# A change to a kernel

A Trainium2 kernel in Tile for eight cores. Each change is traced through the code before it is run; then its result is given, and at the end why.

## The inputs

From the reference program:

~~~python
D_MODEL = 1024
BATCH = 1
SEQ = 512
DEPTH = 1
S5_WIDTH = 512
S5_GROUP = 16
S5_GROUPS = S5_WIDTH // S5_GROUP
S5_STATE = 64
S5_DT_MIN = 1e-3
S5_DT_MAX = 1e-1
DA_HEADS = 4
DA_HEAD_DIM = 64
DA_V_DIM = 2 * DA_HEAD_DIM
DA_QK_WIDTH = DA_HEADS * 2 * DA_HEAD_DIM
DA_V_WIDTH = DA_HEADS * DA_V_DIM
DA_SUBLN_EPS = 1e-5
Q_BLOCK = 128
RW_HEAD = 64
RW_WIDTH = 512
RW_HEADS = RW_WIDTH // RW_HEAD
RW_DECAY_LORA = 32
RW_A_LORA = 32
RW_V_LORA = 32
RW_G_LORA = 96
RW_LN_EPS = 64e-5
RW_SHIFT_WIDTH = 3 * RW_WIDTH + RW_DECAY_LORA + RW_A_LORA + RW_G_LORA
N_BRANCH = 3
BRANCH_WIDTH = 512
IN_S5_END = S5_WIDTH
IN_Q_END = IN_S5_END + DA_QK_WIDTH
IN_K_END = IN_Q_END + DA_QK_WIDTH
IN_V_END = IN_K_END + DA_V_WIDTH
IN_RW_END = IN_V_END + RW_SHIFT_WIDTH
N_IN = IN_RW_END + N_BRANCH * D_MODEL
RW_R_END = RW_WIDTH
RW_K_END = 2 * RW_WIDTH
RW_V_END = 3 * RW_WIDTH
RW_W_END = RW_V_END + RW_DECAY_LORA
RW_A_END = RW_W_END + RW_A_LORA
NORM_EPS = 1e-6
~~~

The reference program's inputs, by name, type and shape, before any split over the cores:

~~~text
x: bfloat16 [1, 512, 1024]
norm1_g: bfloat16 [1, 1024]
w_in: bfloat16 [1, 1024, 6816]
s5_lambda_re: bfloat16 [1, 32, 64]
s5_lambda_im: bfloat16 [1, 32, 64]
s5_log_dt: bfloat16 [1, 32]
s5_b_re: bfloat16 [1, 32, 64, 16]
s5_b_im: bfloat16 [1, 32, 64, 16]
s5_c_re: bfloat16 [1, 32, 16, 64]
s5_c_im: bfloat16 [1, 32, 16, 64]
s5_d: bfloat16 [1, 512]
s5_w_glu: bfloat16 [1, 512, 512]
da_q_gain: bfloat16 [1, 2, 64]
da_k_gain: bfloat16 [1, 2, 64]
da_lambda: bfloat16 [1, 4, 64]
da_subln_g: bfloat16 [1, 128]
rw_mu: bfloat16 [1, 1696]
rw_w0: bfloat16 [1, 512]
rw_w2: bfloat16 [1, 32, 512]
rw_a0: bfloat16 [1, 512]
rw_a2: bfloat16 [1, 32, 512]
rw_g2: bfloat16 [1, 96, 512]
rw_k_k: bfloat16 [1, 512]
rw_k_a: bfloat16 [1, 512]
rw_r_k: bfloat16 [1, 8, 64]
rw_ln_g: bfloat16 [1, 512]
rw_ln_b: bfloat16 [1, 512]
rw_v0: bfloat16 [0, 512]
rw_v1: bfloat16 [0, 512, 32]
rw_v2: bfloat16 [0, 32, 512]
w_branch: bfloat16 [1, 3, 512, 1024]
w_out: bfloat16 [1, 1024, 1024]
norm2_g: bfloat16 [1, 1024]
w_ffn_in: bfloat16 [1, 1024, 5632]
w_ffn_out: bfloat16 [1, 2816, 1024]
~~~

## The kernel

This version passes the check below. Parts that the changes do not touch are left out, as marked.

~~~python
import contextlib
import itertools
import math
import re
import numpy as np
import ml_dtypes
import concourse.bass as bass
from concourse import mybir
BF = mybir.dt.bfloat16
F = mybir.dt.float32
I32 = mybir.dt.int32
AF = mybir.ActivationFunctionType
ALU = mybir.AluOpType
AX = mybir.AxisListType
A8 = ("core_a", "core_b", "hbm")
GROUPS = [list(range(8))]
def input_shard_spec():
    return {
        "s5_lambda_re": (None, A8, None),
        "s5_lambda_im": (None, A8, None),
        "s5_log_dt": (None, A8),
        "s5_b_re": (None, A8, None, None),
# ... lines 23 to 39 left out
def _consts():
    i = np.arange(128)[:, None]
    j = np.arange(128)[None, :]
    same = (i // 64) == (j // 64)
    cols = {}
    cols["ident"] = (i == j)
    cols["blk"] = same
    cols["blkc"] = (i == j) - same / 64.0
    cols["mean128"] = np.full((128, 1), 1 / 128.0)
    cols["pair"] = (i % 64) == (j % 64)
    up = same & (i < j)
    upi = same & (i <= j)
    cols["mask4"] = np.concatenate([up, upi, up, upi], 1)
    for s in (1, 2, 4, 8, 16, 32):
        m = ((i // (2 * s)) == (j // (2 * s))) & ((i // s) % 2 == 1) & ((j // s) % 2 == 0)
        cols["low%d" % s] = m
    cols["up1"] = cols["low1"].T
    cols["blk2"] = (i // 64) == np.arange(2)[None, :]
    rst = np.ones((128, 256))
    rst[:, ::64] = 0.0
    cols["rst"] = rst
    off = {}
    ii = np.arange(128)[:, None]
    for n_ in ("E1",):
        e1 = np.zeros((128, 4, 240))
        for g in range(4):
            for c in range(16):
                e1[16 * g + c, g, 112 + c] = 1
        cols["E1"] = e1.reshape(128, -1)
    rr = np.zeros((128, 8, 112))
    for t in range(8):
        for c in range(16):
            rr[16 * t + c, t, 48 + c] = 1
    cols["RR"] = rr.reshape(128, -1)
    cols["J"] = (ii % 16 == j % 16) & (ii // 16 == 7 - j // 16)
    cols["nv"] = np.broadcast_to(np.concatenate([np.arange(9), 8 * np.arange(1, 65)])[None, :], (128, 73))
    mats = []
    n = 0
    for k, v in cols.items():
        v = np.asarray(v, np.float32)
        off[k] = (n, v.shape[1])
        n += v.shape[1]
        mats.append(v)
    tab = np.concatenate(mats, 1).astype(ml_dtypes.bfloat16)
    kk = np.arange(256)[None, :]
    qi = np.arange(128)[:, None]
    lo_t = np.where(kk <= qi, 0.0, -1e30)
    hi_t = np.where(kk <= 128 + qi, 0.0, -1e30)
    one, zero = np.ones((128, 1)), np.zeros((128, 1))
    am = np.stack([np.concatenate(v, 1) for v in ((lo_t, hi_t, one, zero), (hi_t, lo_t, zero, one))], 0).astype(ml_dtypes.bfloat16)
    return tab, off, am
_ORDER = (
    "R42WR4B5RBRBRB2RB2RBRBR3BRBR6BRBR3BR3BR5B4RBR25WR8BARBRARBR2AR2AR2AR3AWA2B3ARAR3AWA13B4ABAR2BR2ABABARBABABRAB2"
    "RBAB2RB2A10RBAR4ARARBARAR2ABR3BRBARARBRABRABRA33RBAR2AB2A10B10R3B5ARB3RBAB2R2WARABRB2AB3A21RA5RA4WAR3A2RARARAR"
    "B3RB3A2B4RBWB26ABAR4B5AB2RB9R2ARBAWARA2B6RB7AB3R2ABA5R4BR4B15RB9RBRBRB2R12BRARBR5BR7B2R4BRBABRB3ABR7B8RAR4ABAR"
    "BR7BR5BA3RA2BR7ABAR5B3AB24RB11R7B27R2B2R3BABRBA4R3ABR4B2ABR5BRBAR7B9AR5BRBAR7BR6BR11BR5BR27BR5BR6BR5BR2BR4B3RB"
    "R2BRABAR2BRAB2R3BA3R2ABRAR5A3RBR4BRBRBRBRBRBRBRBRBR3BA7B5ARB2A5BAB25A5R2"
)
def _merge(streams, order):
    for key, n in re.findall(r"([A-Z])(\d*)", order):
        for _ in range(int(n or 1)):
            next(streams[key], None)
    for g in streams.values():
        for _ in g:
            pass
def kernel(tc, ins, outs):
    nc = tc.nc
    V, S, PE, P = nc.vector, nc.scalar, nc.tensor, nc.gpsimd
    SP = nc.sync
    tab, off, am = _consts()
    tab_d = nc.inline_tensor(tab, name="ctab")
    am_d = nc.inline_tensor(am, name="amask")
    with (
        tc.sbuf_pool(name="c", bufs=1) as cp,
        tc.sbuf_pool(name="w", bufs=2) as wp,
        tc.psum_pool(name="psr", bufs=4) as pr_,
        tc.psum_pool(name="psb", bufs=1) as pb_,
        tc.psum_pool(name="psa", bufs=3) as pa_,
        contextlib.ExitStack() as es,
    ):
        def T(shape, dt=BF, name=None, tag=None):
            return cp.tile(shape, dt, name=name, tag=tag or name)
        def PS(shape, dt=F):
            return pr_.tile(shape, dt, name="ps", tag="ps")
        def PB(shape, dt=F):
            return pb_.tile(shape, dt, name="pb", tag="pb")
        def PA(shape, dt=F):
            return pa_.tile(shape, dt, name="pa", tag="pa")
        ncol = tab.shape[1]
        ct = T([128, ncol], BF, "ct")
        def C(name, n=None):
            o, w = off[name]
            return ct[:, o:o + (n or w)]
        ctr = itertools.count()
        def rsq(y, x):
            t = T([128, 8], F, "nt%d" % next(ctr))
            n = x.shape[1]
            V.tensor_scalar(out=y.bitcast(I32), in0=x.bitcast(I32), scalar1=-0.5, scalar2=float(0x5F3759DF), op0=ALU.mult, op1=ALU.add)
            yield
            for _ in range(2):
                V.tensor_tensor(out=t[:, 0:n], in0=y, in1=y, op=ALU.mult)
                yield
                V.scalar_tensor_tensor(out=t[:, 0:n], in0=t[:, 0:n], scalar=-0.5, in1=x, op0=ALU.mult, op1=ALU.mult)
                yield
                V.scalar_tensor_tensor(out=y, in0=t[:, 0:n], scalar=1.5, in1=y, op0=ALU.add, op1=ALU.mult)
                yield
        def now(gen):
            for _ in gen:
                pass
        xs = []
        xin = ins["x"][0].rearrange("(t p) d -> t p d", p=128)
        for t in range(4):
            x_t = T([128, 1024], BF, "x%d" % t)
            (SP if t < 2 else S).dma_start(out=x_t[:], in_=xin[t])
            xs.append(x_t)
        S.dma_start(out=ct[:, 0:128], in_=tab_d[:, 0:128])
        pid_pe = PE.partition_id()
        pid = SP.partition_id()
        prg = T([8, 128], BF, "prg")
        S.dma_start(out=prg[:], in_=ins["norm1_g"][0].rearrange("(k p) -> k p", p=128))
# ... lines 160 to 162 left out
        S.dma_start(out=ct[:, off["nv"][0]:], in_=tab_d[:, off["nv"][0]:])
        ldt = T([128, 4], BF, "ldt")
        P.dma_start(out=ldt[:], in_=ins["s5_log_dt"][0:1, :].to_broadcast([128, 4]))
        P.dma_start(out=prB[0:2, :], in_=ins["s5_lambda_re"][0].rearrange("(s g) p -> s (g p)", s=2))
        P.dma_start(out=prB[2:4, :], in_=ins["s5_lambda_im"][0].rearrange("(s g) p -> s (g p)", s=2))
# ... lines 168 to 171 left out
        RW = 2048
        def loadw(name, start, n):
            t_ = T([128, 8, n], BF, name)
            SP.dma_start(out=t_[:], in_=wi[:, :, bass.ds(start, n)] if not isinstance(start, int) else wi[:, :, start:start + n])
            return t_
# ... lines 177 to 181 left out
        xT = T([128, 8, 514], BF, "xT")
        rsB = T([128, 514], F, "rsB")
        Bz = T([128, 2, 2, 240], BF, "Bz")
        Bp = T([128, 4, 2, 64], BF, "Bp")
        Kp = T([128, 4, 2, 64], BF, "Kp")
# ... lines 187 to 189 left out
        def row2(eng, tile_, r, ap):
            eng.dma_start(out=tile_[r:r + 1, :].rearrange("o (d c) -> o d c", d=2), in_=ap.unsqueeze(1).to_broadcast([1, 2, 64]))
        def setrow(tile_, names):
            for i, n in enumerate(names):
                prow[n] = (tile_, i)
# ... lines 195 to 200 left out
        wlo = loadw("wlo", RW + 1536, 160)
        wk = loadw("wk", RW + 512 + pid * 64, 64)
        wr = loadw("wr", RW + pid * 64, 64)
        wv = loadw("wv", RW + 1024 + pid * 64, 64)
        SP.dma_start(out=ct[:, 128:off["E1"][0]], in_=tab_d[:, 128:off["E1"][0]])
# ... lines 206 to 212 left out
        P.dma_start(out=prA[4:5, 0:96], in_=mu[0:1, 1600:1696])
# ... lines 214 to 217 left out
        P.dma_start(out=g2w[:], in_=ins["rw_g2"][0])
# ... lines 219 to 221 left out
        SP.dma_start(out=br_[:], in_=ins["s5_b_re"][0].rearrange("(s g) p c -> (g p) s c", s=2))
        SP.dma_start(out=bi_[:], in_=ins["s5_b_im"][0].rearrange("(s g) p c -> (g p) s c", s=2))
# ... lines 224 to 227 left out
        SP.dma_start(out=ct[:, off["E1"][0]:off["nv"][0]], in_=tab_d[:, off["E1"][0]:off["nv"][0]])
        wkk = loadw("wkk", 1024 + head * 128, 128)
        wq = loadw("wq", 512 + head * 128, 128)
        wvv = loadw("wvv", 1536 + head * 128, 128)
        amk = T([128, 514], BF, "amk")
        SP.dma_start(out=amk[:], in_=am_d[bass.ds(par, 1), :, :].rearrange("o p k -> p (o k)"))
        SP.dma_start(out=prC[0:1, :], in_=ins["da_q_gain"][0:1].rearrange("o a b -> o (a b)"))
        SP.dma_start(out=prC[1:2, :], in_=ins["da_k_gain"][0:1].rearrange("o a b -> o (a b)"))
        SP.dma_start(out=prC[2:3, :], in_=ins["da_subln_g"][0:1, :])
        SP.dma_start(out=prC[3:7, :].rearrange("g (q c) -> g q c", q=8), in_=ins["s5_d"][0].rearrange("(g c) -> g c", g=4).unsqueeze(1).to_broadcast([4, 8, 16]))
        lvB = T([128, 4, 64], BF, "lvB")
        SP.dma_start(out=lvB[:].rearrange("p a b -> p (a b)"), in_=ins["da_lambda"].rearrange("o a b -> o (a b)").to_broadcast([128, 256]))
        wglu = T([128, 8, 64], BF, "wglu")
        wbA = T([128, 8, 128], BF, "wbA")
        wbB = T([128, 4, 128], BF, "wbB")
        wbC = T([128, 8, 128], BF, "wbC")
        for h in range(2):
            SP.dma_start(out=wglu[64 * h:64 * h + 64], in_=ins["s5_w_glu"][0].rearrange("(r c) m -> c r m", c=64))
        wg = [loadw("wg%d" % n, 3744 + n * 1024 + pid * 128, 128) for n in range(3)]
        for h in range(2):
            SP.dma_start(out=wbA[64 * h:64 * h + 64], in_=ins["w_branch"][0, 0].rearrange("(r c) m -> c r m", c=64))
            SP.dma_start(out=wbC[64 * h:64 * h + 64], in_=ins["w_branch"][0, 2].rearrange("(r c) m -> c r m", c=64))
        SP.dma_start(out=wbB[:], in_=ins["w_branch"][0, 1].rearrange("(r c) m -> c r m", c=128))
        wo = T([128, 8, 1024], BF, "wo")
        SP.dma_start(out=wo[:], in_=ins["w_out"][0].rearrange("(r c) m -> c r m", c=128))
        xr = T([128, 512], BF, "xr")
        g2B = T([128, 512], BF, "g2B")
        for h in range(2):
            SP.dma_start(out=xr[64 * h:64 * h + 64, :], in_=ins["x"][0, bass.ds(pid * 64, 64), 512 * h:512 * h + 512])
            SP.dma_start(out=g2B[64 * h:64 * h + 64, :], in_=ins["norm2_g"][0:1, 512 * h:512 * h + 512].to_broadcast([64, 512]))
        wfg = T([128, 8, 352], BF, "wfg")
        wfu = T([128, 8, 352], BF, "wfu")
        wfi = ins["w_ffn_in"][0].rearrange("(k p) c -> p k c", p=128)
        SP.dma_start(out=wfg[:], in_=wfi[:, :, bass.ds(pid * 352, 352)])
        SP.dma_start(out=wfu[:], in_=wfi[:, :, bass.ds(pid * 352 + 2816, 352)])
        yga, yaa, yba, yca = (T([128, 8, 256], BF, n) for n in ("yga", "yaa", "yba", "yca"))
        ma = T([128, 8, 64], BF, "ma")
        AG = "R p f -> S p R f"
        def bcast(cc, i, dst, src, **kw):
            n = cc.remote_dma_broadcast_einops(dst, src, remote_sem=cc.sems[i], **kw)
            cc.wait_inc(cc.sems[i], n, acquire=[dst])
        cc1 = es.enter_context(tc.collective(replica_groups=GROUPS, shared_outs=[yga[:], yaa[:], yba[:], yca[:], ma[:]], sems=5))
        ident = C("ident")
        V.memset(kc[:], 0.0)
        S.activation(kc[:, 7:8], kc[:, 6:7], AF.Exp)
        idf = T([128, 128], F, "idf")
        P.tensor_copy(idf[:], ident)
        prf = T([128, 128], F, "prf")
        g1c = T([128, 8], F, "g1c")
        ss = T([128, 4], F, "ss")
        mse = T([128, 4], F, "mse")
        rs1 = T([128, 4], F, "rs1")
        pgc = PS([128, 8], BF)
        PE.transpose(pgc[:], prg[:], ident[0:8, 0:8])
        V.tensor_copy(g1c[:], pgc[:])
        def bcol(dst, col_):
            PE.matmul(dst, col_.to_broadcast([128, 128]), idf[:], start=True, stop=True)
        def gfold(eng, w_ap, n):
            eng.tensor_tensor(out=w_ap, in0=w_ap, in1=g1c[:].unsqueeze(2).to_broadcast([128, 8, n]), op=ALU.mult)
        pcs = {}
        def col(name):
            t_, r = prow[name]
            return pcs[t_][:, r:r + 1]
        def pcol(nm, t_, ps):
            pp = ps([128, 32], BF)
            PE.transpose(pp[:], t_[:], ident[0:32, 0:32])
            pc = T([128, 32], F, "pc" + nm)
            V.tensor_copy(pc[:], pp[:])
            pcs[nm] = pc
            return pc
        def bcol2(dst, c2):
            for c in range(2):
                PE.matmul(dst[64 * c:64 * c + 64], c2[:, c:c + 1].to_broadcast([128, 64]), idf[:], start=True, stop=True)
        whl = T([128, 4, 8, 128], BF, "whl")
        gt = T([128, 3, 512], BF, "gt")
        pcd = T([128, 16], F, "pcd")
        pcA_d = T([128, 16], F, "pcA_d")
        def proj_fold(w, m0, m):
            z = PS([128, 257])
            for k in range(8):
                for h in range(2):
                    PE.matmul(z[64 * h:64 * h + 64, :], w[:, k, m0:m0 + m], xT[:, k, 1 + 256 * h:258 + 256 * h], start=k == 0, stop=k == 7)
                    yield
            return z
        def shift(z, mi, out, h, p=128, sfx=""):
            zs = T([128, 257], F, "zs" + sfx)
            if h is None:
                V.tensor_tensor(out=zs[:], in0=z[:], in1=rsF[:], op=ALU.mult)
                yield
            else:
                V.tensor_tensor(out=zs[0:p], in0=z[0:p], in1=rsB[0:p, 1 + 256 * h:258 + 256 * h], op=ALU.mult)
                yield
            t1 = T([128, 256], F, "sh" + sfx)
            S.activation(t1[0:p, :], zs[0:p, 1:257], AF.Copy, scale=pcA_d[0:p, mi:mi + 1])
            yield
            V.scalar_tensor_tensor(out=out, in0=zs[0:p, 0:256], scalar=pcs["A"][0:p, mi:mi + 1], in1=t1[0:p, :], op0=ALU.mult, op1=ALU.add)
            yield
# ... lines 325 to 329 left out
        def stream_r():
            for t in range(4):
                junk = wp.tile([128, 1024], BF, name="junk")
                pt = PS([128, 8, 128], BF)
                for k in range(8):
                    PE.transpose(pt[:, k, :], xs[t][:, 128 * k:128 * k + 128], ident)
                    yield
                if t % 2 == 0:
                    S.activation(junk[:], xs[t][:], AF.Square, accum_out=ss[:, t:t + 1])
                    yield
                    V.tensor_copy(xT[:, :, 2 + 128 * t:130 + 128 * t], pt[:])
                    yield
                else:
                    V.scalar_tensor_tensor(out=junk[:], in0=xs[t][:], scalar=1.0, in1=xs[t][:], op0=ALU.mult, op1=ALU.mult, accum_out=ss[:, t:t + 1])
                    yield
                    S.copy(xT[:, :, 2 + 128 * t:130 + 128 * t], pt[:])
                    yield
            V.tensor_scalar(out=mse[:], in0=ss[:], scalar1=1.0 / 1024, scalar2=1e-6, op0=ALU.mult, op1=ALU.add)
            yield
            gfold(V, wlo[:, :, 0:64], 64)
            yield
            yield from rsq(rs1[:], mse[:])
            prb = PS([128, 512])
            for t in range(4):
                bcol(prb[:, 128 * t:128 * t + 128], rs1[:, t:t + 1])
                yield
            gfold(V, wk[:], 64)
            yield
            V.tensor_copy(rsF[0:64, 1:257], prb[0:64, 0:256])
            yield
            V.tensor_copy(rsF[64:128, :], prb[64:128, 255:512])
            yield
            S.copy(rsB[:, 2:514], prb[:])
            yield
            zl = yield from proj_fold(wlo, 0, 64)
            zk = yield from proj_fold(wk, 0, 64)
            gfold(V, wr[:], 64)
            yield
            gfold(V, wv[:], 64)
            yield
            zr = yield from proj_fold(wr, 0, 64)
            zv = yield from proj_fold(wv, 0, 64)
            pc = pcol("A", prA, PA)
            yield
            V.tensor_scalar(out=pcA_d[:, 0:5], in0=pc[:, 0:5], scalar1=-1.0, scalar2=1.0, op0=ALU.mult, op1=ALU.add)
            yield
            V.tensor_scalar(out=pcA_d[:, 5:7], in0=pc[:, 5:7], scalar1=0.5, scalar2=None, op0=ALU.mult)
            yield
            V.tensor_scalar(out=pcA_d[:, 7:8], in0=col("k_a"), scalar1=-1.0, scalar2=1.0, op0=ALU.mult, op1=ALU.add)
            yield
            k_ = T([128, 256], BF, "k_")
            lo = T([128, 256], BF, "lo")
            yield from shift(zl, 3, lo[:], None)
            yield from shift(zk, 1, k_[:], None)
            kk2 = wp.tile([128, 256], BF, name="kk2", tag="t5")
            S.activation(kk2[:], k_[:], AF.Square, scale=col("k_k"))
            yield
            pkk = PS([128, 2, 2])
            for j in range(2):
                PE.matmul(pkk[:, j, :], kk2[:, 128 * j:128 * j + 128], C("blk2"), start=True, stop=True)
                yield
            kns = T([128, 8], F, "kns")
            V.tensor_scalar(out=kns[:, 0:4], in0=pkk[:].rearrange("p a b -> p (a b)"), scalar1=1e-24, scalar2=None, op0=ALU.max)
            yield
            yield from rsq(kns[:, 4:8], kns[:, 0:4])
            kn = PS([128, 256])
            for j in range(2):
# ... lines 397 to 400 left out
            yield
            yield from shift(zr, 0, r_[:], None)
            yield from shift(zv, 2, v_[:], None)
            lot = T([128, 256], BF, "lot")
            S.activation(lot[:], lo[:], AF.Tanh)
# ... lines 406 to 436 left out
            PL = T([128, 4], F, "PL")
# ... lines 438 to 441 left out
            AR = T([128, 2, 2, 128], BF, "AR")
# ... lines 443 to 447 left out
            def j2(ap):
                return ap.rearrange("p (j t) -> p j t", j=2)
            def c4(ap):
                return ap.rearrange("p (c t) -> p c t", c=4)
# ... lines 452 to 470 left out
            MB = T([128, 4, 512], BF, "MB")
            Tm = [T([128, 2, 128], BF, "Tm%d" % h) for h in range(2)]
            TT = [T([128, 2, 128], BF, "TT%d" % h) for h in range(2)]
            idb = ident.unsqueeze(1).to_broadcast([128, 2, 128])
            def mk(name):
                return C(name).unsqueeze(1).to_broadcast([128, 2, 128])
# ... lines 477 to 512 left out
            def tk(i):
                return ptk[:, i].rearrange("p j (h c) -> p h j c", h=2)
# ... lines 515 to 530 left out
            for lv in (2, 4, 8, 16, 32):
                for h in range(2):
                    pg = PS([128, 2, 128])
                    for j in range(2):
                        PE.matmul(pg[:, j, :], MB[:, 2 * h + j, 0:128], Tm[h][:, j, :], start=True, stop=True)
                        yield
                    Gm = wp.tile([128, 2, 128], BF, name="Gm%d" % h)
                    V.tensor_tensor(out=Gm[:], in0=pg[:], in1=mk("low%d" % lv), op=ALU.mult)
                    yield
                    pT2 = PS([128, 2, 2, 128])
                    pTT, pT = pT2[:, 0], pT2[:, 1]
                    for j in range(2):
                        PE.matmul(pTT[:, j, :], ident, TT[h][:, j, :], start=True, stop=False)
                        yield
                        PE.matmul(pTT[:, j, :], Gm[:, j, :], TT[h][:, j, :], start=False, stop=True)
                        yield
                        if lv < 32:
                            PE.matmul(pT[:, j, :], TT[h][:, j, :], ident, start=True, stop=False)
                            yield
                            PE.matmul(pT[:, j, :], TT[h][:, j, :], Gm[:, j, :], start=False, stop=True)
                            yield
                    V.tensor_copy(TT[h][:], pTT)
# ... lines 553 to 556 left out
            WU = T([128, 4, 2, 64], BF, "WU")
            for h in range(2):
                pWU = PS([128, 2, 128])
                for j in range(2):
                    b = 2 * h + j
                    PE.matmul(pWU[:, j, :], TT[h][:, j, :], AXt[:, b].rearrange("p a c -> p (a c)"), start=True, stop=True)
                    yield
                V.tensor_copy(WU[:, 2 * h:2 * h + 2].rearrange("p b a c -> p b (a c)"), pWU[:])
                yield
            dg = T([128, 4, 64], BF, "dg")
            for h in range(2):
                hs = slice(64 * h, 64 * h + 64)
                V.tensor_tensor(out=dg[hs], in0=ident[hs, hs].unsqueeze(1).to_broadcast([64, 4, 64]), in1=PL[hs].unsqueeze(2).to_broadcast([64, 4, 64]), op=ALU.mult)
                yield
            QT = T([128, 256], BF, "QT")
            Mt = T([128, 4, 64], BF, "Mt")
            Cs = T([128, 4, 64], F, "Cs")
            Sb = T([128, 4, 64], BF, "Sb")
            pCM = PS([128, 2, 4, 64])
            pMt, pC = pCM[:, 0], pCM[:, 1]
            pQ = PS([128, 256])
            yp = [PS([128, 256]) for h in range(2)]
            for h in range(2):
                hs = slice(64 * h, 64 * h + 64)
                for j in range(2):
                    b = 2 * h + j
                    for c2 in range(2):
                        c = 2 * b + c2
                        if c == 7:
                            continue
                        hd, sl = (c + 1) // 4, (c + 1) % 4
                        PE.matmul(pC[64 * hd:64 * hd + 64, sl, :], Bp[:, b, c2, :], WU[:, b, 1, :], start=True, stop=False)
                        yield
                        PE.matmul(pC[64 * hd:64 * hd + 64, sl, :], Kp[:, b, c2, :], Vt[:, b, :], start=False, stop=True)
                        yield
                    PE.matmul(pMt[hs, 2 * j:2 * j + 2, :], WU[:, b, 0, :], Bp[:, b].rearrange("p a c -> p (a c)"), start=True, stop=True)
                    yield
                for j in range(2):
                    b = 2 * h + j
                    PE.matmul(pQ[hs, 128 * j:128 * j + 128], WU[:, b, 0, :], MB[:, b, 128:256], start=True, stop=True)
                    yield
                for j in range(2):
                    b = 2 * h + j
                    PE.matmul(yp[h][hs, 128 * j:128 * j + 128], WU[:, b, 1, :], MB[:, b, 128:256], start=j == 0, stop=False, skip_group_check=True)
                    yield
                    PE.matmul(yp[h][hs, 128 * j:128 * j + 128], Vt[:, b, :], MB[:, b, 384:512], start=False, stop=False, skip_group_check=True)
                    yield
                V.tensor_tensor(out=Mt[hs], in0=pMt[hs], in1=dg[hs], op=ALU.add)
                yield
                V.tensor_tensor(out=j2(QT[hs]), in0=j2(pQ[hs]), in1=AR[hs, :, 1, :], op=ALU.add)
                yield
            S.copy(Sb[0:64, 1, :], pC[0:64, 1, :])
# ... lines 609 to 613 left out
            for c in range(1, 8):
                h, ci = c // 4, c % 4
                hs = slice(64 * h, 64 * h + 64)
                if c < 7:
                    hd, sl = (c + 1) // 4, (c + 1) % 4
                    ds_ = slice(64 * hd, 64 * hd + 64)
                    pS = PS([128, 64])
                    PE.matmul(pS[ds_, :], Mt[hs, ci, :], Sb[hs, ci, :], start=True, stop=True)
                    yield
                    V.tensor_tensor(out=Sb[ds_, sl, :], in0=pS[ds_, :], in1=Cs[ds_, sl, :], op=ALU.add)
                    yield
                PE.matmul(yp[h][hs, 64 * ci:64 * ci + 64], Sb[hs, ci, :], QT[hs, 64 * ci:64 * ci + 64], start=False, stop=ci == 3, skip_group_check=True)
                yield
            ysb = T([128, 256], BF, "ysb")
# ... lines 628 to 634 left out
            ysq = wp.tile([128, 256], BF, name="ysq", tag="t5")
# ... lines 636 to 662 left out
        def stream_b():
# ... lines 664 to 672 left out
            def s(i):
                return sp[:, :, i]
# ... lines 675 to 721 left out
            E_ = T([128, 2, 2, 9], F, "E_")
# ... lines 723 to 756 left out
            def bv3(i):
                return bw[:, i, :].rearrange("p (s c) -> p s c", s=2)
# ... lines 759 to 775 left out
            CA = T([128, 2, 2, 9, 16], BF, "CA")
            def cprod(dst, n, a, neg):
                sh = [128, 2, n, 16]
                t1 = T([128, 2, 9, 16], F, "cp1")
                t2 = T([128, 2, 9, 16], F, "cp2")
                def e(i):
                    return E_[:, i, :, 0:n].unsqueeze(3).to_broadcast(sh)
                def b(i):
                    return a(i).unsqueeze(2).to_broadcast(sh)
# ... lines 785 to 811 left out
            RR = C("RR").rearrange("p (i m) -> p i m", i=8)
# ... lines 813 to 817 left out
            U = T([128, 4, 64], BF, "U")
# ... lines 819 to 867 left out
            X = T(sh4, BF, "X")
# ... lines 869 to 951 left out
            tg = wp.tile([128, 256], BF, name="tg")
# ... lines 953 to 967 left out
        def stream_a():
# ... lines 969 to 1067 left out
            for j in range(2):
                n = 256 * (j + 1)
                pr = []
                for c in range(2):
# ... lines 1072 to 1082 left out
                    pe_ = wp.tile([128, 512], BF, name="pe%d" % c, tag=("junk", "xn")[c])
# ... lines 1084 to 1094 left out
                for b in range(2 * (j + 1)):
                    PE.transpose(patt[:, 2 * j + b, :], pr[1][:, 128 * b:128 * b + 128], ident)
                    yield
            atT = T([128, 6, 128], BF, "atT")
            V.tensor_copy(atT[:], patt[:])
            yield
            po = PA([128, 256])
            for j in range(2):
                for b in range(2 * (j + 1)):
                    PE.matmul(po[:, 128 * j:128 * j + 128], vt[:, b, :], atT[:, 2 * j + b, :], start=b == 0, stop=b == 2 * j + 1)
                    yield
            osq = T([128, 256], BF, "osq")
            S.activation(osq[:], po[:], AF.Square)
            yield
            pos = PA([128, 2])
            for j in range(2):
                PE.matmul(pos[:, j:j + 1], osq[:, 128 * j:128 * j + 128], C("mean128", 1), start=True, stop=True)
# ... lines 1112 to 1114 left out
            yield
            yield from rsq(os_[:, 2:4], os_[:, 0:2])
            orp = PA([128, 256])
            for j in range(2):
                bcol(orp[:, 128 * j:128 * j + 128], os_[:, 2 + j:3 + j])
# ... lines 1120 to 1125 left out
            yield
            bcast(cc1, 2, yba[:], ob[:], repeat=AG)
            yield
        def stream_w():
            gfold(P, wlo[:, :, 64:160], 96)
            yield
            for i, w_ in enumerate((wkk, wq)):
                P.tensor_tensor(out=whl[:, 2 * i], in0=w_[:], in1=g1c[:].unsqueeze(2).to_broadcast([128, 8, 128]), op=ALU.mult)
                yield
            gfold(P, wvv[:], 128)
            yield
            for n in range(3):
                gfold(P, wg[n][:], 128)
                yield
            P.tensor_copy(prf[:], C("pair"))
            yield
        with tc.manual_schedule(engines={mybir.EngineType.PE, mybir.EngineType.Activation, mybir.EngineType.DVE, mybir.EngineType.Pool}):
            _merge({"R": stream_r(), "B": stream_b(), "A": stream_a(), "W": stream_w()}, _ORDER)
        wfod = ins["w_ffn_out"][0].rearrange("(r q) m -> q r m", q=352)
        shared = ["x0", "x1", "x2", "x3", "Bz", "sX1", "sX2", "wq", "wkk", "wvv", "wlo", "wg0", "wg1", "wg2"]
        wfo = {}
        i = 0
        for t in range(3):
            n = min(128, 352 - 128 * t)
            for q in range(2):
                if t == 0:
                    wt = T([128, 4, 1024], BF, "wfoq%d" % q, tag=("xT", "whl")[q])
                    SP.dma_start(out=wt[0:n], in_=wfod[128 * t:128 * t + n, 4 * q:4 * q + 4])
                    for r in range(4):
                        wfo[t, 4 * q + r] = wt[:, r, :]
                    continue
                rs_ = list(range(4 * q, 4 * q + 4))
                if (t, q) == (2, 1):
                    wt = T([128, 2, 1024], BF, "wfop", tag="MB")
                    SP.dma_start(out=wt[0:n], in_=wfod[128 * t:128 * t + n, 6:8])
                    wfo[t, 6], wfo[t, 7] = wt[:, 0, :], wt[:, 1, :]
                    rs_ = rs_[:2]
                for r in rs_:
                    wt = T([128, 1024], BF, "wfo%d" % i, tag=shared[i])
                    SP.dma_start(out=wt[0:n], in_=wfod[128 * t:128 * t + n, r])
                    wfo[t, r] = wt
                    i += 1
        mg = T([128, 512], F, "mg")
        mgb = T([128, 512], BF, "mgb")
        pB = PS([128, 512])
        for t in range(4):
            for hd in range(4):
                PE.matmul(pB[:, 128 * t:128 * t + 128], wbB[:, hd, :], yba[:, 2 * hd + (0, 1, 1, 0)[t], 128 * (t // 2):128 * (t // 2) + 128], start=hd == 0, stop=hd == 3)
        V.tensor_tensor(out=mg[:], in0=pB[:], in1=gt[:, 1, :], op=ALU.mult)
        for (w_, ya, n, last) in ((wbA, yaa, 0, False), (wbC, yca, 2, True)):
            pr = [PS([128, 256]) for h in range(2)]
            for r in range(8):
                for h in range(2):
                    hs = slice(64 * h, 64 * h + 64)
                    PE.matmul(pr[h][:], w_[hs, r, :], ya[hs, r, :], start=r == 0, stop=r == 7)
            for h in range(2):
                sl = slice(256 * h, 256 * h + 256)
                tm = wp.tile([128, 256], F, name="tm", tag="sh")
                V.tensor_tensor(out=tm[:], in0=pr[h][:], in1=gt[:, n, sl], op=ALU.mult)
                V.tensor_tensor(out=(mgb if last else mg)[:, sl], in0=tm[:], in1=mg[:, sl], op=ALU.add)
        bcast(cc1, 4, ma[:], mgb[:].rearrange("p (s f) -> p s f", s=8), rearrange="R p S f -> S p R f")
        es.close()
        ha = T([128, 8, 512], BF, "ha", tag="hT")
        aat = [T([128, 8, 64], BF, "aa%d" % t) for t in range(3)]
        cc2 = es.enter_context(tc.collective(replica_groups=GROUPS, shared_outs=[ha[:]] + [a[:] for a in aat], sems=5))
        px = PS([128, 512])
        for r in range(8):
            for h in range(2):
                PE.matmul(px[64 * h:64 * h + 64, :], ma[:, r, :], wo[:, r, 512 * h:512 * h + 512], start=r == 0, stop=r == 7)
        x2 = T([128, 512], F, "x2r", tag="gt")
        V.tensor_tensor(out=x2[:], in0=px[:], in1=xr[:], op=ALU.add)
        jk = T([128, 512], BF, "jk", tag="ks2")
        s2 = T([128, 1], F, "s2")
        S.activation(jk[:], x2[:], AF.Square, accum_out=s2[:])
        ps2 = PS([128, 1])
        PE.matmul(ps2[:], prf[:], s2[:], start=True, stop=True)
        r2 = T([128, 1], F, "r2")
        x2m = T([128, 1], F, "x2m")
        V.tensor_scalar(out=x2m[:], in0=ps2[:], scalar1=1.0 / 1024, scalar2=1e-6, op0=ALU.mult, op1=ALU.add)
        now(rsq(r2[:], x2m[:]))
        h2 = T([128, 512], BF, "h2", tag="kT")
        V.scalar_tensor_tensor(out=h2[:], in0=x2[:], scalar=r2[:], in1=g2B[:], op0=ALU.mult, op1=ALU.mult)
        ph2 = PS([128, 4, 128], BF)
        for j in range(4):
            PE.transpose(ph2[:, j, :], h2[:, 128 * j:128 * j + 128], ident)
        h2T = T([128, 4, 128], BF, "h2T")
        V.tensor_copy(h2T[:], ph2[:])
        bcast(cc2, 0, ha[:], h2T[:].rearrange("p j q -> p (j q)"), repeat=AG)
        hav = ha[:].rearrange("p r (j h q) -> p r j h q", j=4, h=2)
        px3 = PS([128, 512])
        aas = []
        for t in range(3):
            n = min(128, 352 - 128 * t)
            pg = PS([128, 512])
            pu_ = PS([128, 512])
            for (w_, dst) in ((wfg, pg), (wfu, pu_)):
                for k in range(8):
                    PE.matmul(dst[0:n, :], w_[:, k, 128 * t:128 * t + n], hav[:, :, k % 4, k // 4, :], start=k == 0, stop=k == 7)
            sl_ = wp.tile([128, 512], F, name="sl", tag="junk")
            S.activation(sl_[0:n, :], pg[0:n, :], AF.Silu)
            aT = T([128, 512], BF, "aT%d" % t, tag=("Bp", "Kp", "AXt")[t])
            if n < 128:
                P.memset(aT[n:128, :], 0.0)
            V.tensor_tensor(out=aT[0:n, :], in0=pu_[0:n, :], in1=sl_[0:n, :], op=ALU.mult)
            aa = aat[t]
            bcast(cc2, 1 + t, aa[:], aT[:].rearrange("p (s f) -> p s f", s=8), rearrange="R p S f -> S p R f")
            aas.append((aa, n))
        for t in range(3):
            aa, n = aas[t]
            for r in range(8):
                for h in range(2):
                    PE.matmul(px3[64 * h:64 * h + 64, :], aa[0:n, r, :], wfo[t, r][0:n, 512 * h:512 * h + 512], start=t == 0 and r == 0, stop=t == 2 and r == 7)
        of = T([128, 512], BF, "of", tag="ks2")
        V.tensor_tensor(out=of[:], in0=px3[:], in1=x2[:], op=ALU.add)
        oa = ha
        bcast(cc2, 4, oa[:], of[:], repeat=AG)
        for h in range(2):
            SP.dma_start(out=outs[0][0, :, 512 * h:512 * h + 512].rearrange("(r q) f -> q r f", r=8), in_=oa[64 * h:64 * h + 64])
~~~

## The check

Each version is built for the chip and then run in the instruction-level simulator with its race detector on. The run must end, and the outputs must be finite and agree with the reference within bounds. A version can fail by a data race, a semaphore race, a deadlock, NaN or inf, wrong values, a read of memory that it has not written, or a refusal by the build. The simulator fills memory that was never written with NaN and refuses most reads of bytes that still belong to an earlier tile. Tile gives a tile its slot at its first write; tiles of one tag take their slots in the order in which the code first writes them, while other ready work may be reordered; a deadlock over slots is found when the kernel is built. The race detector takes semaphore waits and drains, with what follows from them, as order. Queue order serves between TensorE's matmuls and transposes, except in the row-tile case below; on another engine it does not order a compute instruction's write after an earlier compute instruction's read, whatever the distance. It also counts as data races, when nothing orders them, two engines on one PSUM bank and 32-partition quadrant, reads included; two matmuls from different row tiles of one tiling mode into one bank and quadrant; and two Pool instructions in which different Q7 cores both read or both write the same 16 partitions, the cores being counted from each operand's start partition. A wait on an engine's compute instruction covers its earlier compute instructions. Most reads of SBUF or PSUM bytes last written under another tensor's name are refused, padding included.

## Change 1, to the kernel above

~~~diff
--- before.py
+++ after.py
@@ -89,19 +89,18 @@
     am = np.stack([np.concatenate(v, 1) for v in ((lo_t, hi_t, one, zero), (hi_t, lo_t, zero, one))], 0).astype(ml_dtypes.bfloat16)
     return tab, off, am
 _ORDER = (
-    "R42WR4B5RBRBRB2RB2RBRBR3BRBR6BRBR3BR3BR5B4RBR25WR8BARBRARBR2AR2AR2AR3AWA2B3ARAR3AWA13B4ABAR2BR2ABABARBABABRAB2"
-    "RBAB2RB2A10RBAR4ARARBARAR2ABR3BRBARARBRABRABRA33RBAR2AB2A10B10R3B5ARB3RBAB2R2WARABRB2AB3A21RA5RA4WAR3A2RARARAR"
-    "B3RB3A2B4RBWB26ABAR4B5AB2RB9R2ARBAWARA2B6RB7AB3R2ABA5R4BR4B15RB9RBRBRB2R12BRARBR5BR7B2R4BRBABRB3ABR7B8RAR4ABAR"
-    "BR7BR5BA3RA2BR7ABAR5B3AB24RB11R7B27R2B2R3BABRBA4R3ABR4B2ABR5BRBAR7B9AR5BRBAR7BR6BR11BR5BR27BR5BR6BR5BR2BR4B3RB"
-    "R2BRABAR2BRAB2R3BA3R2ABRAR5A3RBR4BRBRBRBRBRBRBRBRBR3BA7B5ARB2A5BAB25A5R2"
+    "F4R3BR6BRBR2BR2BR5BR7BR3BR20BF17R3B2RBR10BR2BR2WR2BR5BWR4B2R13ARA3R2AR2WR2AR3BR3AR6ABRARAR11ARBR4A3R3B3A4RAR5A"
+    "2RAR2ARA3RBARB2RBA3BA8BRABA2RBA2BABAB3ABAB5RB2AB3RBRARBRBRAB4ABRBRB4A2F8R3B4RABA2R2ARARB3ABR2B5RBRB2RB2A2RAR3B"
+    "R4F7R3B2R3BR4ARB3ARBRABRARBABR3B2R5ARBRBR2BRBRBARB2R2ABRBA2RA2RB3R2B2ABR3BAR2BAR2B2ARBRABRB2A2B6RBA3R5BRBR2BAR"
+    "2AB3RB11R2ARBR2AR2AR4BRB2RB2ABARB4RAB3A2BRAB3AFR9B3AB9R2BARB2RWBR2ARA2BRA2RB2ABABRB3AB4R2ARBRABR3F2R2B2RBRB2R2"
+    "BRAR3A2F5B3RB6ABARB3R7BR2A3RA2RAR2BA5R2BR3ABRA3RAR3ABA2RA4BR3AFRARAR2ARA2RARBARBAB2RBABA2RA3BA5RBARAR3AR4B2RB3"
+    "RB2R2AB10AB4WB7RB6AB4RB9AB9ABARB3R2B2RB5ARBRB4ABA2BRB2RBABAR11BR2AR9BR2BAR5AR2AR4BRAB4RARB5RBRAB2RARBR2BRBRARF"
+    "RARBA3BRBA2BRBRBRBRBWRB2ARB3AB2RBRBR4B2R3ARBAR2AB2A2R2BRABARAB2ARB2RABAB3ABWB2AB3A2BABRAB2A3B4WA2"
 )
 def _merge(streams, order):
     for key, n in re.findall(r"([A-Z])(\d*)", order):
         for _ in range(int(n or 1)):
             next(streams[key], None)
-    for g in streams.values():
-        for _ in g:
-            pass
 def kernel(tc, ins, outs):
     nc = tc.nc
     V, S, PE, P = nc.vector, nc.scalar, nc.tensor, nc.gpsimd
@@ -112,13 +111,24 @@
     with (
         tc.sbuf_pool(name="c", bufs=1) as cp,
         tc.sbuf_pool(name="w", bufs=2) as wp,
-        tc.psum_pool(name="psr", bufs=4) as pr_,
-        tc.psum_pool(name="psb", bufs=1) as pb_,
-        tc.psum_pool(name="psa", bufs=3) as pa_,
+        tc.psum_pool(name="psr", bufs=3) as pr_,
+        tc.psum_pool(name="psb", bufs=2) as pb_,
+        tc.psum_pool(name="psa", bufs=2) as pa_,
+        tc.psum_pool(name="psf", bufs=1) as pf_,
         contextlib.ExitStack() as es,
     ):
         def T(shape, dt=BF, name=None, tag=None):
             return cp.tile(shape, dt, name=name, tag=tag or name)
+        fz = T([128, 2], BF, "fz")
+        V.memset(fz[:], 0.0)
+        pf = pf_.tile([128, 512], F, name="pf")
+        def warm(n, cols):
+            for _ in range(n):
+                PE.matmul(pf[:, 0:cols], fz[:, 0:1].to_broadcast([128, 128]), fz[:, 0:1].to_broadcast([128, cols]), start=True, stop=True)
+        def warmer():
+            while True:
+                yield
+                warm(1, 256)
         def PS(shape, dt=F):
             return pr_.tile(shape, dt, name="ps", tag="ps")
         def PB(shape, dt=F):
@@ -277,6 +287,7 @@
         ss = T([128, 4], F, "ss")
         mse = T([128, 4], F, "mse")
         rs1 = T([128, 4], F, "rs1")
+        warm(10, 512)
         pgc = PS([128, 8], BF)
         PE.transpose(pgc[:], prg[:], ident[0:8, 0:8])
         V.tensor_copy(g1c[:], pgc[:])
@@ -1140,7 +1151,7 @@
             P.tensor_copy(prf[:], C("pair"))
             yield
         with tc.manual_schedule(engines={mybir.EngineType.PE, mybir.EngineType.Activation, mybir.EngineType.DVE, mybir.EngineType.Pool}):
-            _merge({"R": stream_r(), "B": stream_b(), "A": stream_a(), "W": stream_w()}, _ORDER)
+            _merge({"R": stream_r(), "B": stream_b(), "A": stream_a(), "W": stream_w(), "F": warmer()}, _ORDER)
         wfod = ins["w_ffn_out"][0].rearrange("(r q) m -> q r m", q=352)
         shared = ["x0", "x1", "x2", "x3", "Bz", "sX1", "sX2", "wq", "wkk", "wvv", "wlo", "wg0", "wg1", "wg2"]
         wfo = {}
@@ -1165,79 +1176,86 @@
                     SP.dma_start(out=wt[0:n], in_=wfod[128 * t:128 * t + n, r])
                     wfo[t, r] = wt
                     i += 1
-        mg = T([128, 512], F, "mg")
-        mgb = T([128, 512], BF, "mgb")
-        pB = PS([128, 512])
-        for t in range(4):
-            for hd in range(4):
-                PE.matmul(pB[:, 128 * t:128 * t + 128], wbB[:, hd, :], yba[:, 2 * hd + (0, 1, 1, 0)[t], 128 * (t // 2):128 * (t // 2) + 128], start=hd == 0, stop=hd == 3)
-        V.tensor_tensor(out=mg[:], in0=pB[:], in1=gt[:, 1, :], op=ALU.mult)
-        for (w_, ya, n, last) in ((wbA, yaa, 0, False), (wbC, yca, 2, True)):
-            pr = [PS([128, 256]) for h in range(2)]
+        with tc.manual_schedule(engines={mybir.EngineType.PE}):
+            mg = T([128, 512], F, "mg")
+            mgb = T([128, 512], BF, "mgb")
+            pB = PS([128, 512])
+            for t in range(4):
+                for hd in range(4):
+                    PE.matmul(pB[:, 128 * t:128 * t + 128], wbB[:, hd, :], yba[:, 2 * hd + (0, 1, 1, 0)[t], 128 * (t // 2):128 * (t // 2) + 128], start=hd == 0, stop=hd == 3)
+            V.tensor_tensor(out=mg[:], in0=pB[:], in1=gt[:, 1, :], op=ALU.mult)
+            for (w_, ya, n, last, pool) in ((wbA, yaa, 0, False, PA), (wbC, yca, 2, True, PB)):
+                pr = [pool([128, 256]) for h in range(2)]
+                for r in range(8):
+                    for h in range(2):
+                        hs = slice(64 * h, 64 * h + 64)
+                        PE.matmul(pr[h][:], w_[hs, r, :], ya[hs, r, :], start=r == 0, stop=r == 7)
+                for h in range(2):
+                    sl = slice(256 * h, 256 * h + 256)
+                    tm = wp.tile([128, 256], F, name="tm", tag="sh")
+                    V.tensor_tensor(out=tm[:], in0=pr[h][:], in1=gt[:, n, sl], op=ALU.mult)
+                    V.tensor_tensor(out=(mgb if last else mg)[:, sl], in0=tm[:], in1=mg[:, sl], op=ALU.add)
+            bcast(cc1, 4, ma[:], mgb[:].rearrange("p (s f) -> p s f", s=8), rearrange="R p S f -> S p R f")
+            es.close()
+            ha = T([128, 8, 512], BF, "ha", tag="hT")
+            aat = [T([128, 8, 64], BF, "aa%d" % t) for t in range(3)]
+            cc2 = es.enter_context(tc.collective(replica_groups=GROUPS, shared_outs=[ha[:]] + [a[:] for a in aat], sems=5))
+            warm(5, 512)
+            px = PS([128, 512])
             for r in range(8):
                 for h in range(2):
-                    hs = slice(64 * h, 64 * h + 64)
-                    PE.matmul(pr[h][:], w_[hs, r, :], ya[hs, r, :], start=r == 0, stop=r == 7)
+                    PE.matmul(px[64 * h:64 * h + 64, :], ma[:, r, :], wo[:, r, 512 * h:512 * h + 512], start=r == 0, stop=r == 7)
+            x2 = T([128, 512], F, "x2r", tag="gt")
+            V.tensor_tensor(out=x2[:], in0=px[:], in1=xr[:], op=ALU.add)
+            jk = T([128, 512], BF, "jk", tag="ks2")
+            s2 = T([128, 1], F, "s2")
+            S.activation(jk[:], x2[:], AF.Square, accum_out=s2[:])
+            warm(5, 512)
+            ps2 = PS([128, 1])
+            PE.matmul(ps2[:], prf[:], s2[:], start=True, stop=True)
+            r2 = T([128, 1], F, "r2")
+            x2m = T([128, 1], F, "x2m")
+            V.tensor_scalar(out=x2m[:], in0=ps2[:], scalar1=1.0 / 1024, scalar2=1e-6, op0=ALU.mult, op1=ALU.add)
+            now(rsq(r2[:], x2m[:]))
+            h2 = T([128, 512], BF, "h2", tag="kT")
+            V.scalar_tensor_tensor(out=h2[:], in0=x2[:], scalar=r2[:], in1=g2B[:], op0=ALU.mult, op1=ALU.mult)
+            warm(7, 512)
+            ph2 = PS([128, 4, 128], BF)
+            for j in range(4):
+                PE.transpose(ph2[:, j, :], h2[:, 128 * j:128 * j + 128], ident)
+            h2T = T([128, 4, 128], BF, "h2T")
+            V.tensor_copy(h2T[:], ph2[:])
+            bcast(cc2, 0, ha[:], h2T[:].rearrange("p j q -> p (j q)"), repeat=AG)
+            warm(8, 512)
+            hav = ha[:].rearrange("p r (j h q) -> p r j h q", j=4, h=2)
+            px3 = PS([128, 512])
+            aas = []
+            for t in range(3):
+                n = min(128, 352 - 128 * t)
+                pg = PA([128, 512])
+                pu_ = PB([128, 512])
+                for (w_, dst) in ((wfg, pg), (wfu, pu_)):
+                    for k in range(8):
+                        PE.matmul(dst[0:n, :], w_[:, k, 128 * t:128 * t + n], hav[:, :, k % 4, k // 4, :], start=k == 0, stop=k == 7)
+                sl_ = wp.tile([128, 512], F, name="sl", tag="junk")
+                S.activation(sl_[0:n, :], pg[0:n, :], AF.Silu)
+                aT = T([128, 512], BF, "aT%d" % t, tag=("Bp", "Kp", "AXt")[t])
+                if n < 128:
+                    P.memset(aT[n:128, :], 0.0)
+                V.tensor_tensor(out=aT[0:n, :], in0=pu_[0:n, :], in1=sl_[0:n, :], op=ALU.mult)
+                aa = aat[t]
+                bcast(cc2, 1 + t, aa[:], aT[:].rearrange("p (s f) -> p s f", s=8), rearrange="R p S f -> S p R f")
+                aas.append((aa, n))
+            for t in range(3):
+                aa, n = aas[t]
+                if t:
+                    warm(4, 512)
+                for r in range(8):
+                    for h in range(2):
+                        PE.matmul(px3[64 * h:64 * h + 64, :], aa[0:n, r, :], wfo[t, r][0:n, 512 * h:512 * h + 512], start=t == 0 and r == 0, stop=t == 2 and r == 7)
+            of = T([128, 512], BF, "of", tag="ks2")
+            V.tensor_tensor(out=of[:], in0=px3[:], in1=x2[:], op=ALU.add)
+            oa = ha
+            bcast(cc2, 4, oa[:], of[:], repeat=AG)
             for h in range(2):
-                sl = slice(256 * h, 256 * h + 256)
-                tm = wp.tile([128, 256], F, name="tm", tag="sh")
-                V.tensor_tensor(out=tm[:], in0=pr[h][:], in1=gt[:, n, sl], op=ALU.mult)
-                V.tensor_tensor(out=(mgb if last else mg)[:, sl], in0=tm[:], in1=mg[:, sl], op=ALU.add)
-        bcast(cc1, 4, ma[:], mgb[:].rearrange("p (s f) -> p s f", s=8), rearrange="R p S f -> S p R f")
-        es.close()
-        ha = T([128, 8, 512], BF, "ha", tag="hT")
-        aat = [T([128, 8, 64], BF, "aa%d" % t) for t in range(3)]
-        cc2 = es.enter_context(tc.collective(replica_groups=GROUPS, shared_outs=[ha[:]] + [a[:] for a in aat], sems=5))
-        px = PS([128, 512])
-        for r in range(8):
-            for h in range(2):
-                PE.matmul(px[64 * h:64 * h + 64, :], ma[:, r, :], wo[:, r, 512 * h:512 * h + 512], start=r == 0, stop=r == 7)
-        x2 = T([128, 512], F, "x2r", tag="gt")
-        V.tensor_tensor(out=x2[:], in0=px[:], in1=xr[:], op=ALU.add)
-        jk = T([128, 512], BF, "jk", tag="ks2")
-        s2 = T([128, 1], F, "s2")
-        S.activation(jk[:], x2[:], AF.Square, accum_out=s2[:])
-        ps2 = PS([128, 1])
-        PE.matmul(ps2[:], prf[:], s2[:], start=True, stop=True)
-        r2 = T([128, 1], F, "r2")
-        x2m = T([128, 1], F, "x2m")
-        V.tensor_scalar(out=x2m[:], in0=ps2[:], scalar1=1.0 / 1024, scalar2=1e-6, op0=ALU.mult, op1=ALU.add)
-        now(rsq(r2[:], x2m[:]))
-        h2 = T([128, 512], BF, "h2", tag="kT")
-        V.scalar_tensor_tensor(out=h2[:], in0=x2[:], scalar=r2[:], in1=g2B[:], op0=ALU.mult, op1=ALU.mult)
-        ph2 = PS([128, 4, 128], BF)
-        for j in range(4):
-            PE.transpose(ph2[:, j, :], h2[:, 128 * j:128 * j + 128], ident)
-        h2T = T([128, 4, 128], BF, "h2T")
-        V.tensor_copy(h2T[:], ph2[:])
-        bcast(cc2, 0, ha[:], h2T[:].rearrange("p j q -> p (j q)"), repeat=AG)
-        hav = ha[:].rearrange("p r (j h q) -> p r j h q", j=4, h=2)
-        px3 = PS([128, 512])
-        aas = []
-        for t in range(3):
-            n = min(128, 352 - 128 * t)
-            pg = PS([128, 512])
-            pu_ = PS([128, 512])
-            for (w_, dst) in ((wfg, pg), (wfu, pu_)):
-                for k in range(8):
-                    PE.matmul(dst[0:n, :], w_[:, k, 128 * t:128 * t + n], hav[:, :, k % 4, k // 4, :], start=k == 0, stop=k == 7)
-            sl_ = wp.tile([128, 512], F, name="sl", tag="junk")
-            S.activation(sl_[0:n, :], pg[0:n, :], AF.Silu)
-            aT = T([128, 512], BF, "aT%d" % t, tag=("Bp", "Kp", "AXt")[t])
-            if n < 128:
-                P.memset(aT[n:128, :], 0.0)
-            V.tensor_tensor(out=aT[0:n, :], in0=pu_[0:n, :], in1=sl_[0:n, :], op=ALU.mult)
-            aa = aat[t]
-            bcast(cc2, 1 + t, aa[:], aT[:].rearrange("p (s f) -> p s f", s=8), rearrange="R p S f -> S p R f")
-            aas.append((aa, n))
-        for t in range(3):
-            aa, n = aas[t]
-            for r in range(8):
-                for h in range(2):
-                    PE.matmul(px3[64 * h:64 * h + 64, :], aa[0:n, r, :], wfo[t, r][0:n, 512 * h:512 * h + 512], start=t == 0 and r == 0, stop=t == 2 and r == 7)
-        of = T([128, 512], BF, "of", tag="ks2")
-        V.tensor_tensor(out=of[:], in0=px3[:], in1=x2[:], op=ALU.add)
-        oa = ha
-        bcast(cc2, 4, oa[:], of[:], repeat=AG)
-        for h in range(2):
-            SP.dma_start(out=outs[0][0, :, 512 * h:512 * h + 512].rearrange("(r q) f -> q r f", r=8), in_=oa[64 * h:64 * h + 64])
+                SP.dma_start(out=outs[0][0, :, 512 * h:512 * h + 512].rearrange("(r q) f -> q r f", r=8), in_=oa[64 * h:64 * h + 64])
~~~

### Trace

1. The diff, hunk by hunk.
 - `_ORDER` is replaced by a new string that adds the key F. `_merge` loses the loop that ran every generator to its end.
 - PSUM pools: `psr` goes from 4 to 3, `psb` from 1 to 2, `psa` from 3 to 2, and `psf` is new with 1. `fz`, `pf`, `warm` and `warmer` are added.
 - `warm(10, 512)` is added before `pgc`.
 - The `_merge` call gets `"F": warmer()`.
 - The tail moves under `manual_schedule(engines={PE})`. Branch products go to PA and PB, `pg` to PA and `pu_` to PB, and `warm` calls are added. `es.close()` and the entry of `cc2` now sit inside that block.

2. PSUM size. 3 + 2 + 2 + 1 = 8 tiles, each padded to one bank, and there are 8 banks per partition. `pf` is [128, 512] fp32 = 2048 bytes, one bank. The old total was 4 + 1 + 3 = 8. The space fits.

3. `warm`. Both operands are `fz[:, 0:1]` broadcast, bf16 in SBUF, with K = 128. The output has 128 partitions and at most 512 fp32 columns. `V.memset(fz[:], 0.0)` writes all of `fz` under its own name before the first matmul reads it. The stationary operand with step 0 has the same form as `bcol`'s. Nothing reads `pf`, and its bank belongs to no other live tile. All its writers are TensorE matmuls in the full row tile, so TensorE order serves. This closes.

4. `_merge` without its final loop. Does every stream still reach its last instruction? `warmer` never ends, so the old loop could not have stayed. `stream_w` has 1 + 2 + 1 + 3 + 1 = 8 yields, each after its instruction, so 8 steps suffice. The W keys in the new string: three in the first row, one in `2RWBR2`, one in `AB4WB7`, then `BRBWRB2`, `ABWB2` and `B4WA2`. That is 8, so W is complete. The R, A and B totals depend partly on omitted lines, so they cannot be checked here.

5. The slots of `psr`, now 3. In `stream_r` each `pt` is read by one copy and then free, and the four of them rotate. `prb` is read by the two `rsF` copies and by `S.copy(rsB[:, 2:514], prb[:])`, none of which needs a later PS tile. `prb` therefore becomes free.

6. Next come the four projections:
 `zl = yield from proj_fold(wlo, 0, 64)`, `zk = yield from proj_fold(wk, 0, 64)`, then `zr` and `zv`. Each call makes `z = PS([128, 257])`, 1028 bytes, one slot, and issues 8 × 2 = 16 matmuls. The readers are `shift(zl, 3, ...)`, `shift(zk, 1, ...)`, `shift(zr, 0, ...)` and `shift(zv, 2, ...)`. All four stand after the last projection.
 Slots at each first write:
 - `zl`: 1 held.
 - `zk`: 2 held.
 - `zr`: 3 held.
 - `zv`: needs a fourth.
 With 4 buffers this fitted exactly. With 3, the first matmul of `zv` must wait until one of the others is released.

7. Can `zl` be released while PE waits? This alone is not a cycle, since the reader is on VectorE: `V.tensor_tensor(out=zs[:], in0=z[:], in1=rsF[:], op=ALU.mult)`. What stands ahead of it on VectorE in the same stream? After `zv` the stream has `pc = pcol("A", prA, PA)`. It issues `PE.transpose(pp[:], t_[:], ident[0:32, 0:32])` and then `V.tensor_copy(pc[:], pp[:])`. Three `V.tensor_scalar` follow that write `pcA_d` from `pc` or `col("k_a")`, and only then `shift(zl, 3, lo[:], None)`.
 - PE order: zv's 16 matmuls, then the prA transpose.
 - DVE order: the copy of `pp`, the `pcA_d` instructions, then the multiply that reads `zl`.

8. The cycle:
 - zv's first matmul waits for the release of `zl`, `zk` or `zr`.
 - The earliest such release follows the VectorE multiply on `zl`.
 - That multiply stands behind `V.tensor_copy(pc[:], pp[:])`.
 - That copy waits for the transpose into `pp`.
 - The transpose stands on PE behind zv's matmuls.

9. Could another order break it? All four compute engines are under `tc.manual_schedule`, so the order in which the code issues is kept on PE and DVE. `_ORDER` only interleaves different streams. Every member of the cycle is in `stream_r`, whose inner order no string can change. `zk` and `zr` are read even later than `zl`. Does `pp` escape by using PA rather than PS? Its slot may be free, but its instruction is still behind the stalled matmul. The suspicion holds to the end: the cycle closes whatever the string says.

10. A second place, later in `stream_r`: `pCM`, `pQ`, `yp[0]` and `yp[1]` are four PS tiles. `yp[1]` is first written with the other three held. `pQ` is freed by the h = 1 add into `QT`, whose matmuls stand before `yp[1]` on PE. Within the stream this one resolves. A PE-then-DVE pair of another stream placed between could block it.

11. Stream A with 2 PA slots. `po` lives until `orp` is used. `pos` is read before `rsq` and so is free before `orp`'s first write, which gives 2 live. The score tiles near `patt` are in omitted lines and are left open.

12. The tail. `pB` uses PS, the A branch two PA tiles and the C branch two PB tiles, all within the counts. `px`, `ps2` and `ph2` are each consumed before later demand. `px3` holds one PS slot, while `pg` and `pu_` rotate through two slots each. The `warm` calls wait on nothing but `fz` and `pf`. The PE-only order is the code's order, with each producer ahead of its consumer. This closes.

13. Weighing. The cycle of steps 6 to 9 is certain on every interleaving, and it is met when the build assigns slots, before any simulated value exists. The possible incompleteness of R, A or B, if it is only of a stream's last broadcast, would show in a run. The forecast is that the build reports a deadlock over the three `psr` slots at zv's first matmul.

Verdict before the run: it deadlocks (chance of passing: 5 in 100).

### Result

The version deadlocked.

~~~text
concourse.bass_interp.DeadlockException: Deadlock detected!
Tile ps_458 (needed by I-459, InstMatmult from kernel.py::320) is waiting for a slot of tag 'ps' (without tag= or offset=, a tile's tag is its name) of pool 'psr' (bufs=3); all of that tag's slots are held by ps_385, ps_409, ps_433.
Tile wfoq0_1583 (needed by I-1584, InstDMACopy from kernel.py::1164) is waiting for a slot of tag 'xT' of pool 'c' (bufs=1); all of that tag's slots are held by xT_144.
Tile wfoq1_1585 (needed by I-1586, InstDMACopy from kernel.py::1164) is waiting for a slot of tag 'whl' of pool 'c' (bufs=1); all of that tag's slots are held by whl_270.
Tile wfo4_1595 (needed by I-1596, InstDMACopy from kernel.py::1176) is waiting for a slot of tag 'Bz' of pool 'c' (bufs=1); all of that tag's slots are held by Bz_146.
Tile wfo7_1601 (needed by I-1602, InstDMACopy from kernel.py::1176) is waiting for a slot of tag 'wq' of pool 'c' (bufs=1); all of that tag's slots are held by wq_199.
Tile wfo9_1605 (needed by I-1606, InstDMACopy from kernel.py::1176) is waiting for a slot of tag 'wvv' of pool 'c' (bufs=1); all of that tag's slots are held by wvv_201.
Tile wfo10_1607 (needed by I-1608, InstDMACopy from kernel.py::1176) is waiting for a slot of tag 'wlo' of pool 'c' (bufs=1); all of that tag's slots are held by wlo_161.
Tile wfo11_1609 (needed by I-1610, InstDMACopy from kernel.py::1176) is waiting for a slot of tag 'wg0' of pool 'c' (bufs=1); all of that tag's slots are held by wg0_217.
Tile wfo12_1613 (needed by I-1614, InstDMACopy from kernel.py::1176) is waiting for a slot of tag 'wg1' of pool 'c' (bufs=1); all of that tag's slots are held by wg1_219.
Tile wfo13_1615 (needed by I-1616, InstDMACopy from kernel.py::1176) is waiting for a slot of tag 'wg2' of pool 'c' (bufs=1); all of that tag's slots are held by wg2_221.
If the tiles on a line above must be live at the same time, raise bufs= for their tag or give some of them another tag.
[cut]
~~~

## Trying a fix

Steps 6 to 9 of the trace found this fault. The message's first line is its step 7 stall: ps_385, ps_409 and ps_433 are zl, zk and zr in psr (bufs=3), and ps_458 is zv, wanted by I-459. The wfo lines wait downstream. The log is cut. Restoring psr to 4 costs one psb bank.

~~~diff
--- before.py
+++ after.py
@@ -112,6 +112,6 @@
         tc.sbuf_pool(name="c", bufs=1) as cp,
         tc.sbuf_pool(name="w", bufs=2) as wp,
-        tc.psum_pool(name="psr", bufs=3) as pr_,
-        tc.psum_pool(name="psb", bufs=2) as pb_,
+        tc.psum_pool(name="psr", bufs=4) as pr_,
+        tc.psum_pool(name="psb", bufs=1) as pb_,
         tc.psum_pool(name="psa", bufs=2) as pa_,
         tc.psum_pool(name="psf", bufs=1) as pf_,
@@ -1185,5 +1185,5 @@
                     PE.matmul(pB[:, 128 * t:128 * t + 128], wbB[:, hd, :], yba[:, 2 * hd + (0, 1, 1, 0)[t], 128 * (t // 2):128 * (t // 2) + 128], start=hd == 0, stop=hd == 3)
             V.tensor_tensor(out=mg[:], in0=pB[:], in1=gt[:, 1, :], op=ALU.mult)
-            for (w_, ya, n, last, pool) in ((wbA, yaa, 0, False, PA), (wbC, yca, 2, True, PB)):
+            for (w_, ya, n, last, pool) in ((wbA, yaa, 0, False, PA), (wbC, yca, 2, True, PS)):
                 pr = [pool([128, 256]) for h in range(2)]
                 for r in range(8):
~~~

Four psr slots hold zl, zk, zr and zv, and later pCM, pQ and both yp tiles. The total stays 4 + 1 + 2 + 1 = 8 banks, so the warmer keeps its own. The C branch's two live tiles move to psr, since one psb slot cannot hold both; pu_ can rotate through one. The open risks are psa at 2 in stream A's left-out lines, and an order string too short for some stream. Chance of passing: 57 in 100.

The patched version passed the check.

The run confirms that four `psr` slots and one `psb` slot suffice with the new order string and two PA slots; nothing was run on a chip. The patch cures the fault. It gives up part of the change, the 3/2 split of `psr` and `psb`, and the second slot by which `pu_` could overlap. The text before the patch says "step 7 stall", but step 6 names the stall. The hunks were not tested apart.

## Why change 1 failed

The deciding rule is that a slot is taken at first write and comes free after the tile's last access, here that of its last reader. The check's description gives the first half; the second fits the message and the passing run, but neither states it. Before the change, bufs=4 gave each of the four projection results a slot, so `zv`'s matmuls waited for no reader of `zl`, `zk` or `zr`, and the fixed order under `tc.manual_schedule` did no harm.

On a chip. The build stops while the instructions are being ordered, so no program exists and nothing reaches a chip.

The trace in hindsight. Steps 6 to 9 decided the case, and they hold.

Steps 4 and 11 left counts open because lines of the streams are omitted. The patched version keeps the new `_ORDER`, the `_merge` without its final loop and `psa` at 2, and it passes. So no stream lacked a step that the checked outputs need, and two PA slots suffice with this order.

Step 10's doubt concerned three slots and was not run: the failing version stopped earlier, and the patched version gives `pCM`, `pQ` and both `yp` tiles four. Step 12 counted the C branch on two PB tiles. In the patched version those tiles are in `psr`, after `pB`, and `pu_` uses the single `psb` slot in turn.

To carry over. When a change lowers `bufs` of a tag under a fixed engine order, count the tiles written before one of them comes free. If they exceed `bufs`, check whether anything queued ahead of the reader that would free the first one needs an instruction queued behind the stalled write. When a bank is moved back from another pool, count that pool's live tiles again as well.
